# A change to a kernel

A Trainium2 kernel in raw Bass. Each change is traced through the code before it is run; then its result is given, and at the end why.

## The inputs

From the reference program:

~~~python
D_MODEL = 1024
BATCH = 1
SEQ = 512
DEPTH = 2
GRID_W = 64
CTX_LEN = 256
CHUNK = 64
GLA_HEADS = 4
GLA_DK = 64
GLA_DV = 128
GLA_GATE_RANK = 16
GLA_GATE_TAU = 16.0
ATT_Q_HEADS = 8
ATT_KV_HEADS = 2
ATT_HEAD_DIM = 64
ATT_GROUP = ATT_Q_HEADS // ATT_KV_HEADS
ROPE_AXIS_DIM = ATT_HEAD_DIM // 2
ROPE_THETA = 10000.0
Q_BLOCK = 128
HGRN_HEADS = 8
HGRN_DF = 128
HGRN_DV = D_MODEL // HGRN_HEADS
D_FF = ((8 * D_MODEL + 3 * 256 - 1) // (3 * 256)) * 256
EVEN_SIZES = (GLA_HEADS * GLA_DK, GLA_HEADS * GLA_DK, GLA_HEADS * GLA_DV, GLA_HEADS * GLA_DV, 2 * GLA_GATE_RANK,
              ATT_Q_HEADS * ATT_HEAD_DIM, ATT_KV_HEADS * ATT_HEAD_DIM, ATT_KV_HEADS * ATT_HEAD_DIM)
ODD_SIZES = (HGRN_HEADS * HGRN_DF,) * 3 + (HGRN_HEADS * HGRN_DV,) * 2
EVEN_MIX = GLA_HEADS * GLA_DV + ATT_Q_HEADS * ATT_HEAD_DIM
ODD_MIX = HGRN_HEADS * HGRN_DV
DEPTH_2 = 1
N_BRANCHES = 2
EPS = 1e-6
F32 = jnp.float32
DN_HEADS = 8
DN_DK = 128
DN_DV = 128
DN_CONV = 5
DN_CHUNK = 64
def setup_inputs(seed=0):
    out = dict(first_inputs(seed))
    for name, value in second_inputs(seed + 1).items():
        if name != "x":
            out[name + "_2"] = value
    return out
def setup_inputs(seed=0):
    import zlib
    import numpy as np
    out = dict(_drawn_inputs(seed))
    spreads = {}
    factors = {'norm_post_mix': 2.925,
     'norm_pre_ffn': 2.74,
     'norm_post_ffn': 3.254,
     'gla_b_gate': 5.496,
     'gla_out_norm': 4.129,
     'att_q_norm': 8.0,
     'att_k_norm': 8.0,
     'hgrn_lower_bounds': 8.0,
     'hgrn_out_norm': 4.314,
     'ctx_2': 3.491,
     'ada_b_2': 3.054,
     'norm1_g_2': 7.563,
     'norm2_g_2': 4.283,
     'dn_norm_g_2': 8.0,
     'q_a_norm_g_2': 8.0,
     'kv_a_norm_g_2': 8.0,
     'q_norm_g_2': 8.0,
     'k_norm_g_2': 8.0}
    for name, (base, spread) in spreads.items():
        noise = np.random.default_rng([zlib.crc32(name.encode()), seed]).standard_normal(out[name].shape)
        drawn = base * np.exp(spread * noise) if base else spread * noise
        out[name] = jnp.asarray(drawn.astype(out[name].dtype))
    for name, factor in factors.items():
        out[name] = (out[name] * factor).astype(out[name].dtype)
    return out
~~~

## The kernel

This version passes the check below. Parts that the changes do not touch are left out, as marked.

~~~python
import contextlib
import concourse.bass as bass
from concourse import mybir
F32 = mybir.dt.float32
U32 = mybir.dt.uint32
ALU = mybir.AluOpType
ACT = mybir.ActivationFunctionType
AX = mybir.AxisListType
P = 128
D = 1024
KD = D // P
CTX, LAT = 256, 512
N_TOK = CTX + LAT
TILES = N_TOK // P
CTX_TILES = CTX // P
# ... lines 16 to 53 left out
        self.sc, self.row, self.b0, self.b1 = sc, row, b0, b1
        self.w = w.rearrange("(p k) n -> p k n", p=P)
        self.bias = bias.rearrange("(a b g c) -> g a b c", a=1, b=12, g=MOD_GROUPS)
        self.mod = mod.rearrange("r (b g c) -> g r b c", b=12, g=MOD_GROUPS)
def columns(w, tiles, width=512, rows="(p k) n -> p k n", first=0, end=None):
# ... lines 59 to 61 left out
def linear(nc, tag, xT, kt, jobs, out, function, width=512, ring=3):
    jobs = list(jobs)
    tiles = max(len(job[3]) for job in jobs)
    units = [(j, i) for j, job in enumerate(jobs) for i in range(len(job[3]))]
    ends = [sum(len(job[3]) for job in jobs[:j + 1]) for j in range(len(jobs))]
    with (
        nc.sbuf_tensor(f"{tag}_w", [P, ring, kt, width], F32) as wt,
        nc.sbuf_tensor(f"{tag}_stage", [P, 2, tiles, width], F32) as stage,
        nc.psum_tensor(f"{tag}_ps", [P, 8, 512], F32) as ps,
        phase(nc, tag, f"w_in*{2 * ring}", "mm_done", "taken", "stored*2") as (block, S),
    ):
        halves = ((0, kt // 2), (kt // 2, kt))
        out_v = out.rearrange("(m p) n -> p m n", p=P)
        def store(sp, j):
            v, c, wd, its = jobs[j]
# ... lines 77 to 93 left out
        def _(pe):
            for u, (j, i) in enumerate(units):
                wd, t = jobs[j][2], jobs[j][3][i][0]
# ... lines 97 to 105 left out
        def _(act):
            for u, (j, i) in enumerate(units):
                c, wd = jobs[j][1:3]
# ... lines 109 to 124 left out
        ident = sb("ident", P)
# ... lines 126 to 131 left out
        ps = stack.enter_context(nc.psum_tensor(f"{tag}_ps", [P, 8, 512], F32))
        block, S = stack.enter_context(phase(nc, tag, "cond_in", "ident_in", f"x_in*{TILES}", f"w_in*{blocks}", "bias_in", "gain_in", "tables_in", "cond_exp", "cond_own", "cond_done",
                                             "squared", "mean_done", "root_done", "r_done", "xn_done", "turned_a", "turned_d", "taken_a", "taken_d",
                                             "mod_mm", "mod_out", "stored", "cols_in", "mul_done", "hT_a", "hT_d"))
# ... lines 136 to 236 left out
def closing(nc, tag, xT, kt, jobs, x, y, hT, ident, gate, norm, tile0=0, width=512, ring=3, before=None, token0=0, readout=None):
    mod_g, gate_at, gain = gate
    gain_n, mod_n, shift_at, scale_at = norm
    jobs = list(jobs)
    tiles = list(range(tile0, TILES))
# ... lines 242 to 248 left out
    with contextlib.ExitStack() as stack:
# ... lines 250 to 268 left out
        ps = stack.enter_context(nc.psum_tensor(f"{tag}_ps", [P, 8, 512], F32))
        block, S = stack.enter_context(phase(nc, tag, f"w_in*{2 * ring}", "gates_in", "cols_in", "before_in", "gate_done", "mul_done", "mm_done", "squared", "yg_done", "mean_done", "root_done",
                                             "r1_done", "x_done", "x_squared", "x_mean", "x_root", "r2_done", "xn_done", "turned_a", "turned_d", "taken_a", "taken_d", "head_done",
                                             "gain_o_in", "o_squared", "o_sum", "o_mean", "o_root", "o_r", "o_scaled", "o_silu", "o_gate", "o_done", "o_turned", "o_taken_a", "o_taken_d"))
# ... lines 273 to 278 left out
        order = extra + tiles
        nth = {t: n for n, t in enumerate(order)}
        @block.sync
        def _(sp):
            def weights(j):
                v, c, wd, _ = jobs[j]
# ... lines 285 to 306 left out
        def _(pe):
            def turn(t):
                n = nth[t]
                pe.wait_ge(S["xn_done"], n + 1)
                for half, (turned, taken) in enumerate(((S["turned_a"], S["taken_a"]), (S["turned_d"], S["taken_d"]))):
                    pe.wait_ge(taken, n)
                    for k in range(4):
                        mm = nc.tensor.transpose(ps[:, BANKS + half, k * P:(k + 1) * P], y[:, t, 4 * half + k::KD], ident)
                    mm.then_inc(turned, 1)
# ... lines 316 to 419 left out
        def _(dve):
# ... lines 421 to 425 left out
            def normed(t):
# ... lines 427 to 523 left out
def gate_up(nc, tag, hT, w_gate, w_up, hid, tok0, room, mod=None):
# ... lines 525 to 527 left out
    half = KD // 2
# ... lines 529 to 533 left out
    after, left = [], n_mod
# ... lines 535 to 543 left out
    with contextlib.ExitStack() as stack:
# ... lines 545 to 547 left out
        sums = room[:, 0:2 * 4 * half * P].rearrange("p (n s k f) -> p n s k f", n=2, s=4, k=half)
# ... lines 549 to 552 left out
        more = room[:, 2 * 4 * half * P:][:, 0:5 * span].rearrange("p (q n) -> p q n", q=5)
# ... lines 554 to 560 left out
        ps = stack.enter_context(nc.psum_tensor(f"{tag}_ps", [P, 8, 512], F32))
        block, S = stack.enter_context(phase(nc, tag, "w_in*4", "mod_in*2", "bias_in", "t1_done", "t2_done", "t3_done", "t4_done", "s1_done", "s3_done", "s2_done", "s4_done",
                                             "product", "p1_kept", "p2_taken", "p3_taken", "p4_taken", "p5_taken", "p6_taken", "p7_taken", "c22_made", "silu_done", "hid_made",
                                             "mod_mm", "mod_out", "mod_stored"))
        c11_made, c12_made, c21_made, c22_made = S["p2_taken"], S["p3_taken"], S["p4_taken"], S["c22_made"]
        taken = {1: S["p1_kept"], 2: S["p2_taken"], 3: S["p3_taken"], 4: S["p4_taken"], 5: S["p5_taken"], 6: S["p6_taken"], 7: S["p7_taken"]}
# ... lines 567 to 730 left out
        half = 1 << level
        same = a // (2 * half) == b // (2 * half)
# ... lines 733 to 737 left out
GLA_HEADS, GLA_DK, GLA_DV, GLA_RANK, GLA_TAU = 4, 64, 128, 16, 16.0
ATT_HEADS, ATT_KV, ATT_DH = 8, 2, 64
# ... lines 740 to 748 left out
def even_mixer(nc, tag, hT, w_in, w_gate, b_gate, o, og, second, raw, av, cst, ident):
    N, PAIRS, DK = N_TOK, GLA_HEADS // 2, GLA_DK
# ... lines 751 to 758 left out
    units, slots, dense = [], [], []
# ... lines 760 to 768 left out
        tiles = ((0, 1, 2), (3, 4))[n]
# ... lines 770 to 806 left out
        at, out = 0, {}
# ... lines 808 to 813 left out
    with contextlib.ExitStack() as stack:
# ... lines 815 to 824 left out
        bias = sb("bias", 2, PAIRS)
# ... lines 826 to 828 left out
        ps = stack.enter_context(nc.psum_tensor(f"{tag}_ps", [P, 8, 512], F32))
        block, S = stack.enter_context(phase(nc, tag, f"w_in*{ring}", "const_in", "cleared", "mm_done", "evac", "min_done", "log_done", "g_done",
                                             "a_ready", "k_ready", "k_mixed", "q_mixed", "k_scaled", "q_scaled", "t_done", "score", "placed",
                                             "turned", "kd_done", "ds_mm", "state_done", "out_mm", "o_done"))
# ... lines 833 to 865 left out
        def _(pe):
# ... lines 867 to 869 left out
            def quarter(u, q):
# ... lines 871 to 892 left out
                if what == "tokens":
                    wd = sum(c[1] for c in slots[j][3])
# ... lines 895 to 904 left out
                else:
                    pieces = (0, 1) if what == "qk" else [i - n for i in t]
# ... lines 907 to 939 left out
            def turn(p, b):
                if b == 0:
                    pe.wait_ge(S["k_scaled"], LEVELS * (p + 1))
                    pe.wait_ge(S["placed"], 32 * (p + 1))
                k2 = both(p % 2, SET_K, N)
                for n, (i, d) in enumerate(batch(b)):
                    c = turn_order[d][i]
                    mm = nc.tensor.transpose(ps[:, turn_bank[b], n * P:(n + 1) * P], k2[:, d, c * P:(c + 1) * P], ident)
                mm.then_inc(S["turned"], 1)
# ... lines 949 to 993 left out
        def _(act):
            def out(dst, src, scale=1.0):
                nc.scalar.activation(dst, src, ACT.Copy, scale=scale).then_inc(S["evac"], 1)
            def evacuate(u):
# ... lines 998 to 1000 left out
                lat, ctx = ps[:, bank, 0:LAT], ps[:, bank, 0:CTX]
# ... lines 1002 to 1085 left out
        def _(dve):
# ... lines 1087 to 1109 left out
            def scale(p, level):
# ... lines 1111 to 1169 left out
            for p in range(-1, PAIRS):
                for x, quarters in pace(p).items():
                    if p >= 0:
# ... lines 1173 to 1176 left out
                        elif x < 8:
                            scale(p, x - 1)
# ... lines 1179 to 1186 left out
            finish(PAIRS - 1)
def even_attention(nc, tag, raw, av, hT, scan, scan_gain, q_gain, k_gain, I, ident, mods, tokens):
    DH, N = ATT_DH, N_TOK
    oT = hT[:, 4:, :]
    SH = GLA_HEADS
    SW = SH * GLA_DV
    PAIRS, KEY = ATT_HEADS // 2, ATT_HEADS // 2
    scale = DH ** -0.5
    order = [2, 3, 4, 5, 0, 1]
# ... lines 1196 to 1201 stand in the diff
        for m in range(3 if t >= CTX_TILES else 1):
            jobs.append((u, m, "dve" if t >= CTX_TILES and m == 0 else "act"))
    jobs_through, dve_jobs, act_jobs = {}, {}, {}
    n_d = n_a = 0
    for n, (u, m, on) in enumerate(jobs):
        n_d += on == "dve"
        n_a += on == "act"
        jobs_through[u], dve_jobs[n], act_jobs[n] = n + 1, n_d, n_a
    jobs_of = {u: [n for n, job in enumerate(jobs) if job[0] == u] for u in range(len(units))}
    with contextlib.ExitStack() as stack:
# ... lines 1212 to 1216 left out
        swap = sb("swap", P)
        two = sb("two", 2)
# ... lines 1219 to 1221 left out
        rs = sb("rs", 5, TILES, 2)
        rk = sb("rk", P)
        tmp = sb("tmp", 2, LAT)
        st = sb("st", 2, 4, 2)
        probs = sb("probs", 2, 2, N)
# ... lines 1227 to 1229 left out
        sr = sb("scan_r", 3, TILES, SH)
        chunks = [(mod, b) for mod in mods for b in range(mod.b0, mod.b1)]
        n_mod = len(chunks)
        assert n_mod == OPENING + LOOP * PAIRS
        wm = sb("wm", 2, KD, 512)
        ot = sb("mod", n_mod, MOD_PART)
        ps = stack.enter_context(nc.psum_tensor(f"{tag}_ps", [P, 8, 512], F32))
# ... lines 1237 to 1243 stand in the diff
            for g, vec in enumerate((q_gain, k_gain)):
                for a in range(2):
                    sp.dma_start(gain[a * DH:(a + 1) * DH, g:g + 1], vec.rearrange("(p a) -> p a", a=1)).then_inc(S["const_in"], 16)
            for dst, src in ((cos, "rope_cos"), (sin, "rope_sin"), (swap, "rope_swap"), (two, "half_ones")):
                sp.dma_start(dst[:, :], I[src]).then_inc(S["const_in"], 16)
            sp.dma_start(sel[0:2 * TILES, :, :], I["pick_rows"]).then_inc(S["const_in"], 16)
            sp.dma_start(sn[:, :], over_partitions(scan_gain)).then_inc(S["const_in"], 16)
            at = 0
            for mod in mods:
                size = mod.b1 - mod.b0
                for g in range(MOD_GROUPS):
                    sp.dma_start(ot[MOD_ROWS[g], at:at + size, :], mod.bias[g][:, mod.b0:mod.b1, :].broadcast_to([2, size, MOD_PART])).then_inc(S["bias_in"], 16)
                at += size
            for m in range(n_mod):
                if m >= 2:
                    sp.wait_ge(S["mod_mm"], m - 1)
                mod, b = chunks[m]
                sp.dma_start(wm[:, m % 2, :, :], mod.w[:, :, b * 512:(b + 1) * 512]).then_inc(S["mod_in"][m % 2], 16)
                if m == 5:
                    for part, src in tokens:
                        sp.dma_start(part, src).then_inc(S["x_in"], 16)
            sp.wait_ge(S["mod_out"], n_mod)
            at = 0
            for mod in mods:
                size = mod.b1 - mod.b0
                for g in range(MOD_GROUPS):
                    sp.dma_start(mod.mod[g][:, mod.b0:mod.b1, :], ot[MOD_ROWS[g], at:at + size, :]).then_inc(S["mod_stored"], 16)
                at += size
            sp.wait_ge(S["mod_stored"], 16 * MOD_GROUPS * len(mods))
            sp.wait_ge(S["x_in"], 16 * len(tokens))
        tiles = [KEY, *range(PAIRS)]
        squares = probs[:, :, :, :].rearrange("p a b n -> p (a b n)").rearrange("p (t w) -> p t w", w=SW)
        def result(t):
# ... lines 1277 to 1288 stand in the diff
        def _(pe):
            def modulate(m, bank=7):
                mod = chunks[m][0]
                pe.wait_ge(S["mod_in"][m % 2], 16 * (m // 2 + 1))
                if bank == 7:
                    pe.wait_ge(S["mod_out"], m)
# ... lines 1295 to 1298 left out
                mm.then_inc(S["mod_mm"], 1)
# ... lines 1300 to 1306 left out
            pe.wait_ge(S["gained"], 1)
            nc.tensor.matmul(ps[:, 4, :], swap[:, :], raw[:, 0, CTX:], start=True, stop=True).then_inc(S["swapped"], 1)
# ... lines 1309 to 1311 left out
            nc.tensor.transpose(ps[0:2 * TILES, 5, 0:P], rs[:, KEY, :, :].rearrange("p c a -> p (c a)"), ident).then_inc(S["rk_turned"], 1)
            pe.wait_ge(S["rk_copied"], 1)
            for c in range(TILES):
                mm = nc.tensor.matmul(ps[:, 6 if c < CTX_TILES else 7, (c % 6 - (CTX_TILES if c >= CTX_TILES else 0)) * P:][:, 0:P], sel[0:2 * TILES, c, :], rk[0:2 * TILES, :], start=True, stop=True)
            mm.then_inc(S["rk_mm"], 1)
            modulate(2, 2)
            pe.wait_ge(S["k_scaled"], 2)
            nc.tensor.matmul(ps[:, 5, :], swap[:, :], raw[:, KEY, CTX:], start=True, stop=True).then_inc(S["swapped"], 1)
# ... lines 1320 to 1352 stand in the diff
                pe.wait_ge(S["act_taken"], act_jobs[n])
# ... lines 1354 to 1403 stand in the diff
            for n, i in enumerate(tiles):
                if n >= 2:
                    act.wait_ge(S["ss_mm"], n - 1)
                nc.scalar.activation(sq[:, n % 2, :], raw[:, i, :], ACT.Square).then_inc(S["squares"], 1)
            act.wait_ge(S["mean_done"], 1)
            nc.scalar.activation(ms[:, 1, :], ms[:, 0, :], ACT.Sqrt).then_inc(S["root_done"], 1)
            act.wait_ge(S["scan_mean"], 1)
            nc.scalar.activation(sr[:, 2, :, :], sr[:, 1, :, :], ACT.Sqrt).then_inc(S["scan_root"], 1)
            act.wait_ge(S["rk_turned"], 1)
            nc.scalar.copy(rk[0:2 * TILES, :], ps[0:2 * TILES, 5, 0:P]).then_inc(S["rk_copied"], 1)
            for t in range(TILES):
# ... lines 1415 to 1428 stand in the diff
                if u + 1 < len(units):
                    exponents(u + 1)
                if u and (u - 1) % TILES == TILES - 1:
                    store(j - 1, False)
                for n in jobs_of[u]:
                    m, on = jobs[n][1:]
                    if on == "act":
                        act.wait_ge(S["turned"], n + 1)
# ... lines 1437 to 1447 stand in the diff
        @block.gpsimd
        def _(pool):
            pool.wait_ge(S["const_in"], CONSTS)
            for t in range(TILES):
                pool.wait_ge(S["scan_silu"], t + 1)
                nc.gpsimd.tensor_tensor(out_gate(t), out_gate(t), sn[:, :].unsqueeze(1).broadcast_to([P, SH, GLA_DV]), ALU.mult).then_inc(S["scan_gate"], 1)
            for u, (j, t) in enumerate(units):
                pool.wait_ge(S["inverted"], u + 1)
                a = 0
                flat = probs[:, u % 2, a, 0:keys_of(t) * P]
                nc.gpsimd.tensor_scalar(flat, flat, st[:, u % 2, 3, a:a + 1], None, ALU.mult).then_inc(S["normed"], 1)
        @block.vector
        def _(dve):
            def modulated(m, bank):
                dve.wait_ge(S["mod_mm"], m + 1)
                if m == 0:
                    dve.wait_ge(S["bias_in"], 16 * MOD_GROUPS * len(mods))
                for g in range(MOD_GROUPS):
                    ins = nc.vector.tensor_tensor(ot[MOD_ROWS[g], m, :], ps[MOD_ROWS[g], bank, 0:MOD_PART], ot[MOD_ROWS[g], m, :], ALU.add)
                ins.then_inc(S["mod_out"], 1)
            def gained(j):
                nc.vector.tensor_scalar(raw[:, j, :], raw[:, j, :], gain[:, 0:1], None, ALU.mult).then_inc(S["gained"], 1)
            def rope(i, bank, n):
                dve.wait_ge(S["swapped"], n)
                if n > 1:
                    dve.wait_ge(S["roped"], n - 1)
                lat = raw[:, i, CTX:]
                nc.vector.tensor_tensor(tmp[:, 0, :], ps[:, bank, :], sin[:, :], ALU.mult).then_inc(S["rotated"], 1)
                nc.vector.tensor_tensor(tmp[:, 1, :], lat, cos[:, :], ALU.mult).then_inc(S["rotated"], 1)
                dve.wait_ge(S["rotated"], 2 * n)
                nc.vector.tensor_tensor(lat, tmp[:, 0, :], tmp[:, 1, :], ALU.add).then_inc(S["roped"], 1)
# ... lines 1479 to 1482 left out
                nc.vector.tensor_tensor(squares[:, t, :], scan[:, t, 0:SW], scan[:, t, 0:SW], ALU.mult).then_inc(S["scan_sq"], 1)
# ... lines 1484 to 1487 left out
                nc.vector.tensor_reduce(sr[:, 0, t, :], squares[:, t, :].rearrange("p (h f) -> p h f", h=SH), AX.X, ALU.add).then_inc(S["scan_sum"], 1)
            dve.wait_ge(S["scan_sum"], TILES)
            nc.vector.tensor_scalar(sr[:, 1, :, :], sr[:, 0, :, :], 1.0 / GLA_DV, EPS, ALU.mult, ALU.add).then_inc(S["scan_mean"], 1)
            dve.wait_ge(S["root_done"], 1)
            nc.vector.reciprocal(rs[:, :, :, :].rearrange("p i c a -> p (i c a)"), ms[:, 1, :]).then_inc(S["rs_done"], 1)
            dve.wait_ge(S["rk_mm"], 1)
            for half, (t0, t1) in enumerate(((0, CTX), (CTX, N))):
                nc.vector.scalar_tensor_tensor(raw[:, KEY, t0:t1], raw[:, KEY, t0:t1], gain[:, 1:2], ps[:, 6 + half, 0:t1 - t0] if half == 0 else ps[:, 7, 0:LAT],
                                               ALU.mult, ALU.mult).then_inc(S["k_scaled"], 1)
            dve.wait_ge(S["rs_done"], 1)
            nc.vector.tensor_scalar(rs[:, 0:PAIRS, :, :], rs[:, 0:PAIRS, :, :], scale, None, ALU.mult).then_inc(S["rs_done"], 1)
            dve.wait_ge(S["gained"], 1)
            rope(0, 4, 1)
            modulated(0, 0)
            modulated(1, 1)
            dve.wait_ge(S["k_scaled"], 2)
            rope(KEY, 5, 2)
            modulated(2, 2)
            modulated(3, 3)
            dve.wait_ge(S["rs_done"], 2)
            dve.wait_ge(S["scan_root"], 1)
            nc.vector.reciprocal(sr[:, 0, :, :], sr[:, 2, :, :]).then_inc(S["scan_r"], 1)
            dve.wait_ge(S["scan_r"], 1)
            def read_out(t):
                r = sr[:, 0, t, :].unsqueeze(2).broadcast_to([P, SH, GLA_DV])
                nc.vector.tensor_tensor(result(t), result(t), r, ALU.mult).then_inc(S["scan_scaled"], 1)
                dve.wait_ge(S["scan_scaled"], t + 1)
                dve.wait_ge(S["scan_gate"], t + 1)
                nc.vector.tensor_tensor(result(t), result(t), out_gate(t), ALU.mult).then_inc(S["scan_done"], 1)
# ... lines 1517 to 1550 stand in the diff
                        dve.wait_ge(S["turned"], n + 1)
# ... lines 1552 to 1558 stand in the diff
    F, B = 0, 1
    LATENT = TILES - CTX_TILES
    STEPS = 15
    turn_order = ((0, 1, 2, 3, 4), (1, 0, 5, 4, 3))
    batches = ((0, 2), (2, 4), (4, 5))
    levels = range(LEVELS)
# ... lines 1565 to 1570 left out
    units, slots, dense = [], [], []
# ... lines 1572 to 1607 left out
        at, out, total = 0, {}, sum(share)
# ... lines 1609 to 1614 left out
    with contextlib.ExitStack() as stack:
# ... lines 1616 to 1627 left out
        ps = stack.enter_context(nc.psum_tensor(f"{tag}_ps", [P, 8, 512], F32))
        block, S = stack.enter_context(phase(nc, tag, f"w_in*{ring}", "const_in", "top_done", "bounds_exp", "bounds_done", "mm_done", "evac", "q_done",
                                             "a_ready", "k_ready", "k_mixed", "q_mixed", "k_scaled", "q_scaled", "t_done", "score", "placed",
                                             "turned", "kd_done", "ds_mm", "state_done", "out_mm", "o_done", "own"))
        gate_out = sets[:, 0, 0:LATENT * D].rearrange("p (m d) -> p m d", m=LATENT)
        def diagonal(two, at, h, n, first=0):
# ... lines 1634 to 1669 left out
        def _(pe):
# ... lines 1671 to 1718 left out
            def turn(h, b):
                if b == 0:
                    pe.wait_ge(S["k_scaled"], LEVELS * (h + 1))
                if b == 2:
                    pe.wait_ge(S["placed"], 8 * h + 7)
                k2 = both(h % 2, SET_K, N)
                for n, (i, d) in enumerate(batch(b)):
                    c = turn_order[d][i]
                    mm = nc.tensor.transpose(ps[:, (6, 7, 4)[b], n * P:(n + 1) * P], k2[:, d, c * P:(c + 1) * P], ident)
                mm.then_inc(S["turned"], 1)
# ... lines 1729 to 1842 left out
        def _(dve):
# ... lines 1844 to 1849 left out
            dve.sem_inc(S["top_done"], 1)
# ... lines 1851 to 1867 left out
            def scale(h, level):
# ... lines 1869 to 1950 left out
def even_block(nc, I, hT, mix, x, cst, ident, mods, tokens):
    with (
        nc.sbuf_tensor("even_raw", [P, 5, N_TOK], F32) as raw,
        nc.sbuf_tensor("even_av", [P, TILES, ATT_KV * ATT_DH], F32) as av,
# ... lines 1955 to 1959 left out
def feed_forward(nc, tag, x, hT, y, ident, I, layer, mod, later, norm, tile0, before=None):
    with nc.sbuf_tensor(f"{tag}_hid", [P, DFF // P, N_TOK - tile0 * P], F32) as hid:
# ... lines 1962 to 1964 left out
def pair_rows(w):
    half = P // 2
    heads = w[GLA_HEADS * GLA_DV:, :].rearrange("(a j p) n -> a p j n", a=2, p=half)
    scan = w[0:GLA_HEADS * GLA_DV, :].rearrange("(k p) n -> p k n", p=P)
    return ((slice(0, P), scan),), ((slice(0, half), heads[0]), (slice(half, P), heads[1]))
def first_block(nc, I, x, hT, mix, cst, ident, sc, mod2):
# ... lines 1971 to 1983 left out
    with nc.sbuf_tensor("hgrn_sets", [P, 2, 3 * LAT + 4 * N_TOK], F32) as sets:
# ... lines 1985 to 1991 left out
def rope_tables():
    import numpy as np
    half = ATT_DH // 2
    inv = np.float32(10000.0) ** (-np.arange(0, half, 2, dtype=np.float32) / np.float32(half))
    row, col = np.divmod(np.arange(LAT), 64)
    ang = np.concatenate([row.astype(np.float32)[:, None] * inv, col.astype(np.float32)[:, None] * inv], -1)
    ang = np.tile(np.repeat(ang, 2, axis=1).T, (2, 1))
    swap = np.zeros((P, P), np.float32)
    even = np.arange(0, P, 2)
    swap[even + 1, even], swap[even, even + 1] = -1.0, 1.0
    two = np.zeros((P, 2), np.float32)
# ... lines 2003 to 2010 left out
MLA_HEADS, Q_RANK, KV_RANK, NOPE, ROPE, MLA_DV = 8, 384, 256, 128, 64, 128
MLA_DH = NOPE + ROPE
# ... lines 2013 to 2022 left out
def delta_mixer(nc, tag, hT, w_in, taps, a_log, dt_bias, o, o_out, spare, cst, ident):
    H, N = DN_HEADS, N_TOK
# ... lines 2025 to 2036 left out
        at = c * P + (GAP if c >= CTX_TILES else 0)
# ... lines 2038 to 2048 left out
    before, last_in = {}, {}
    for job in sides:
        before[job] = sorted({last_in[b] for b in side_banks[job[0]] if b in last_in}, key=side_n.get)
        last_in.update({b: job for b in side_banks[job[0]]})
    with contextlib.ExitStack() as stack:
# ... lines 2054 to 2075 left out
        qk = sb("qk", 2, 2, LATENT, P)
# ... lines 2077 to 2098 left out
        wd = room[:, 4 * P:8 * P].rearrange("p (a d v) -> p a d v", a=2, d=2)
        w = room[:, 8 * P:16 * P].rearrange("p (d c v) -> p d c v", d=2, c=LATENT)
        ps = stack.enter_context(nc.psum_tensor(f"{tag}_ps", [P, 8, 512], F32))
        block, S = stack.enter_context(phase(nc, tag, "const_in", "ab_in", "w_in*6", "ab_mm", "ab_out", "gates", "gates_act", "g_done", "sums_mm", "sums_exp", "neg_done",
                                             "side", "y_mm", "d_mm", "dt_mm", "ks_mm", "tr_mm", "su_mm", "o_mm",
                                             "padded", "raw", "tap0", "k_silu", "k_sq", "v_silu", "q_silu", "q_sq", "k_turned", "dec_out", "z_start", "y_out", "wd_out", "w_out", "to_out",
                                             "k_root", "q_root",
                                             "conv", "z_cp", "r_done", "w_cp", "w_start", "kk_out", "mt_done", "qk_out", "ssq_out", "ssk_out", "v_scaled", "b_done", "q_scaled", "rho", "s_done",
                                             "o_half", "o_done", "w_ident", "lt_done", "rhs_done", "b_wide", "qk_masked", "t_done", "stored"))
# ... lines 2108 to 2320 left out
        def _(act):
            def raw(what, h):
# ... lines 2323 to 2629 left out
def mla(nc, tag, hT, w_in, w_uq, w_ukv, q_a_gain, kv_a_gain, q_gain, k_gain, spare, v, cst_room, I, ident):
    H, N, PAIRS = MLA_HEADS, N_TOK, MLA_HEADS // 2
    LATENT = TILES - CTX_TILES
    scale = MLA_DH ** -0.5
# ... lines 2634 to 2636 left out
    with contextlib.ExitStack() as stack:
# ... lines 2638 to 2642 left out
        probs = sb("probs", 2, 2, N)
# ... lines 2644 to 2652 left out
        st = sb("st", 2, 4, 2)
# ... lines 2654 to 2662 left out
        swap, RT = cst_room[:, 0:P], cst_room[:, P:P + N]
        oT = hT
# ... lines 2665 to 2711 left out
        def scores_of(a):
            return ps[:, 2 * a:2 * a + 2, 0:N // 2]
# ... lines 2714 to 2720 left out
        def _(pe):
# ... lines 2722 to 2855 left out
            def qk(u):
                i, t = unit_list[u]
                if u:
                    pe.wait_ge(S["exp_done"], 2 * u)
                tok = slice((t - CTX_TILES) * P, (t - CTX_TILES + 1) * P)
                for a in (1, 0):
                    for half in range(2):
                        keys = slice(half * N // 2, (half + 1) * N // 2)
                        nc.tensor.matmul(ps[:, 2 * a + half, 0:N // 2], qn[:, 2 * i + a, tok], kn[:, 2 * i + a, keys], start=True, stop=False)
                for half in range(2):
                    keys = slice(half * N // 2, (half + 1) * N // 2)
                    for a in (1, 0):
                        rows = slice(a * ROPE, (a + 1) * ROPE)
                        mm = nc.tensor.matmul(ps[:, 2 * a + half, 0:N // 2], qp[rows, i, tok], kp[rows, i, keys], start=False, stop=True)
                        if half:
                            mm.then_inc(S["scores"], 1)
            def turn(u):
                for m in range(JOBS):
                    n = JOBS * u + m
                    if m == 0:
                        pe.wait_ge(S["b_normed"], u + 1)
                    if m == 1:
                        pe.wait_ge(S["normed"], u + 1)
                    if n >= 2:
                        pe.wait_ge(*taken_by(n - 2))
                    for q in range(4):
                        b, kt = divmod(4 * m + q, TILES)
                        mm = nc.tensor.transpose(ps[:, 4 + n % 2, q * P:(q + 1) * P], probs[:, u % 2, 1 - b, kt * P:(kt + 1) * P], ident)
                    mm.then_inc(S["turned"], 1)
            def values(i):
                n = JOBS * LATENT * (i + 1) - 1
                pe.wait_ge(*taken_by(n))
                pe.wait_ge(*taken_by(n - 2))
                for a in (1, 0):
                    if i:
                        pe.wait_ge(S["stored"], 2 * (i - 1) + (2 - a))
                    h = 2 * i + a
                    for kt in range(TILES):
                        mm = nc.tensor.matmul(ps[:, 6 + a, :], v[:, kt, h * P:(h + 1) * P], pT[:, (1 - a) * TILES + kt, :], start=kt == 0, stop=kt == TILES - 1)
                    mm.then_inc(S["pv_done"], 1)
# ... lines 2896 to 2989 left out
        def _(dve):
# ... lines 2991 to 3019 left out
            def rope(lat, bank, n):
                dve.wait_ge(S["swapped"], n)
                nc.vector.tensor_tensor(tmp[:, 0, :], ps[:, bank, :], sin[:, :], ALU.mult).then_inc(S["rotated"], 1)
                count[0] += 1
                own(nc.vector.tensor_tensor(tmp[:, 1, :], lat, cos[:, :], ALU.mult))
                nc.vector.tensor_tensor(lat, tmp[:, 0, :], tmp[:, 1, :], ALU.add).then_inc(S["q_roped"], 1)
                dve.wait_ge(S["q_roped"], n)
# ... lines 3027 to 3079 left out
            def highest(u):
                i, t = unit_list[u]
                c = t - CTX_TILES
                s = st[:, u % 2, :, :]
                if u >= 2:
                    dve.wait_ge(S["normed"], u - 1)
                for a in (1, 0):
                    dve.wait_ge(S["scores"], 2 * u + (2 - a))
                    nc.vector.tensor_reduce(s[:, 0, a:a + 1], scores_of(a), AX.XY, ALU.max).then_inc(S["top_done"], 1)
                    dve.wait_ge(S["top_done"], 2 * u + (2 - a))
                    r = sm[:, 5, c * H + 2 * i + a:c * H + 2 * i + a + 1]
                    nc.vector.scalar_tensor_tensor(s[:, 1, a:a + 1], s[:, 0, a:a + 1], -1.0, r, ALU.mult, ALU.mult).then_inc(S["max_done"], 1)
# ... lines 3092 to 3250 left out
def quarter_tables():
# ... lines 3252 to 3257 left out
    swap = np.zeros((P, P), np.float32)
# ... lines 3259 to 3265 left out
def route(nc, tag, hT, I, cst, ones, slot_iota, pick, pick_gateT, gated, load):
    tiles = TILES - CTX_TILES
    E = EXPERTS
    with contextlib.ExitStack() as stack:
# ... lines 3270 to 3276 left out
        taken = sb("taken", tiles, E)
# ... lines 3278 to 3363 left out
def experts(nc, tag, x, x_hat, pick, pick_gateT, gain, mod, w_gate, w_up, w_down, ident, ring, load, piece_in, pool, xs, hid, hidT, out):
# ... lines 3365 to 3368 left out
    pieces = 2 * (KD + len(rows))
# ... lines 3370 to 3389 left out
    with (
        nc.sbuf_tensor(f"{tag}_cols", [P, 3, KD], F32) as cols,
        nc.sbuf_tensor(f"{tag}_mul", [P, KD], F32) as mul,
        nc.sbuf_tensor(f"{tag}_gate", [P, D], F32) as gate,
# ... lines 3394 to 3626 left out
def program(nc, I, out):
    mod2 = nc.dram_tensor("mod2", (2, 6 * D), F32).ap()
    with (
        nc.sbuf_tensor("x_sb", [P, TILES, D], F32) as x,
        nc.sbuf_tensor("room", [P, 2 * TILES * D], F32) as room,
        nc.sbuf_tensor("conditions", [P, 4, KD], F32) as sc,
    ):
        hT = room[:, 0:TILES * D].rearrange("p (k t) -> p k t", k=KD)
        mix = room[:, TILES * D:].rearrange("p (m d) -> p m d", d=D)
        with nc.sbuf_tensor("cst", [P, N_TABLES, P], F32) as cst:
# ... lines 3637 to 3665 left out
~~~

## The check

Each version is built for the chip and then run in the instruction-level simulator with its race detector on. The run must end, and the outputs must be finite and agree with the reference within bounds. A version can fail by a data race, a semaphore race, a deadlock, NaN or inf, wrong values, a read of memory that it has not written, or a refusal by the build. The simulator fills memory that was never written with NaN and refuses most reads of bytes that still belong to an earlier tile. The race detector takes semaphore waits and drains, with what follows from them, as order. Queue order serves between TensorE's matmuls and transposes, except in the row-tile case below; on another engine it does not order a compute instruction's write after an earlier compute instruction's read, whatever the distance. It also counts as data races, when nothing orders them, two engines on one PSUM bank and 32-partition quadrant, reads included; two matmuls from different row tiles of one tiling mode into one bank and quadrant; and two Pool instructions in which different Q7 cores both read or both write the same 16 partitions, the cores being counted from each operand's start partition. A wait on an engine's compute instruction covers its earlier compute instructions. Most reads of SBUF or PSUM bytes last written under another tensor's name are refused, padding included.

## Change 1, to the kernel above

~~~diff
--- before.py
+++ after.py
@@ -1196,6 +1196,7 @@
     units = [(j, t) for j in range(PAIRS) for t in order]
     LAT_UNITS = TILES - CTX_TILES
     OPENING, LOOP = 4, 4
+    TURN, OTHER = 6, 7
     MOD_AT = (0, 1, 3, 4)
     jobs = []
     for u, (j, t) in enumerate(units):
@@ -1237,7 +1238,7 @@
         block, S = stack.enter_context(phase(nc, tag, "const_in", "squares", "ss_mm", "mean_done", "root_done", "rs_done", "rk_turned", "rk_copied", "rk_mm",
                                              "k_scaled", "gained", "swapped", "roped", "scores", "max_done", "exp_done", "normed", "b_normed", "turned",
                                              "dve_taken", "act_taken", "pv_done", "stored", "inverted", "rotated", "top_done",
-                                             "scan_sq", "scan_sum", "scan_mean", "scan_root", "scan_r", "scan_silu", "scan_gate", "scan_scaled", "scan_done", "scan_turned", "scan_taken", "mod_in*2", "bias_in", "mod_mm", "mod_out", "mod_stored", "x_in"))
+                                             "scan_sq", "scan_sum", "scan_mean", "scan_root", "scan_r", "scan_silu", "scan_gate", "scan_scaled", "scan_done", "scan_turned", "scan_taken", "mod_in*2", "bias_in", "mod_mm", "mod_out", "mod_stored", "x_in", "half_bank"))
         CONSTS = 16 * (4 + 6)
         @block.sync
         def _(sp):
@@ -1277,12 +1278,10 @@
             return scan[:, t, 0:SW].rearrange("p (h f) -> p h f", h=SH)
         def out_gate(t):
             return scan[:, t, SW:].rearrange("p (h f) -> p h f", h=SH)
-        def scores_of(a, t):
-            return ps[:, 2 * a:2 * a + 2, 0:N // 2] if t >= CTX_TILES else ps[:, 2 * a, 0:CTX]
+        def scores_of(u, a, k0, k1):
+            return ps[:, 3 * (u % 2):3 * (u % 2) + 3, :].rearrange("p b n -> p (b n)")[:, a * N + k0:a * N + k1]
         def probs_of(u, a, t):
-            if t >= CTX_TILES:
-                return probs[:, u % 2, a, :].rearrange("p (b k) -> p b k", b=2)
-            return probs[:, u % 2, a, 0:CTX]
+            return probs[:, u % 2, a, 0:keys_of(t) * P]
         def keys_of(t):
             return TILES if t >= CTX_TILES else CTX_TILES
         @block.tensor
@@ -1320,33 +1319,35 @@
             modulate(3, 3)
             def qk(u):
                 j, t = units[u]
-                if u:
-                    pe.wait_ge(S["exp_done"], 2 * u)
+                if u >= 2:
+                    pe.wait_ge(S["exp_done"], 2 * (u - 1))
                 if t == order[0]:
                     pe.wait_ge(S["roped"], 2 if j == 0 else j + 2)
-                for half in range(2 if t >= CTX_TILES else 1):
-                    wd = N // 2 if t >= CTX_TILES else CTX
-                    for a in range(2):
-                        rows = slice(a * DH, (a + 1) * DH)
-                        mm = nc.tensor.matmul(ps[:, 2 * a + half, 0:wd], raw[rows, j, t * P:(t + 1) * P], raw[rows, KEY, half * wd:(half + 1) * wd], start=True, stop=True)
-                        if half == (1 if t >= CTX_TILES else 0):
-                            mm.then_inc(S["scores"], 1)
-            def turn(u):
+                pieces = ((0, LAT, N), (1, CTX, N), (0, 0, LAT), (1, 0, CTX)) if t >= CTX_TILES else ((0, 0, CTX), (1, 0, CTX))
+                for n, (a, k0, k1) in enumerate(pieces):
+                    rows = slice(a * DH, (a + 1) * DH)
+                    if n == 3:
+                        pe.wait_ge(S["half_bank"], LAT_UNITS * j + order.index(t) + 1)
+                    mm = nc.tensor.matmul(scores_of(u, a, k0, k1), raw[rows, j, t * P:(t + 1) * P], raw[rows, KEY, k0:k1], start=True, stop=True)
+                    if n == 0 and len(pieces) == 4:
+                        mm.then_inc(S["half_bank"], 1)
+                    if n >= len(pieces) - 2:
+                        mm.then_inc(S["scores"], 1)
+            def turn(u, n):
                 j, t = units[u]
                 n_keys = keys_of(t)
-                for n in jobs_of[u]:
-                    m = jobs[n][1]
-                    if m == 0:
-                        pe.wait_ge(S["b_normed"], u + 1)
-                    if m == 1 or t < CTX_TILES:
-                        pe.wait_ge(S["normed"], u + 1)
-                    if n >= 2:
-                        on = jobs[n - 2][2]
-                        pe.wait_ge(S[f"{on}_taken"], (dve_jobs if on == "dve" else act_jobs)[n - 2])
-                    for i in range(4):
-                        b, kt = divmod(4 * m + i, n_keys)
-                        mm = nc.tensor.transpose(ps[:, 4 + n % 2, i * P:(i + 1) * P], probs[:, u % 2, 1 - b, kt * P:(kt + 1) * P], ident)
-                    mm.then_inc(S["turned"], 1)
+                m = jobs[n][1]
+                if m == 0:
+                    pe.wait_ge(S["b_normed"], u + 1)
+                if m == 1 or t < CTX_TILES:
+                    pe.wait_ge(S["normed"], u + 1)
+                if n:
+                    on = jobs[n - 1][2]
+                    pe.wait_ge(S[f"{on}_taken"], (dve_jobs if on == "dve" else act_jobs)[n - 1])
+                for i in range(4):
+                    b, kt = divmod(4 * m + i, n_keys)
+                    mm = nc.tensor.transpose(ps[:, TURN, i * P:(i + 1) * P], probs[:, u % 2, 1 - b, kt * P:(kt + 1) * P], ident)
+                mm.then_inc(S["turned"], 1)
             def taken(u):
                 n = jobs_of[u][-1]
                 pe.wait_ge(S["dve_taken"], dve_jobs[n])
@@ -1354,50 +1355,50 @@
             def values(j, lat):
                 if j:
                     pe.wait_ge(S["stored"], 2 * j)
+                pe.wait_ge(S["mod_out"], OPENING + LOOP * j + (3 if lat else 4))
                 n_keys = TILES if lat else CTX_TILES
                 for kt in range(n_keys):
                     for a in range(2):
                         rows = slice(a * DH, (a + 1) * DH)
                         src = (pT if lat else pTc)[:, (1 - a) * n_keys + kt, :]
-                        mm = nc.tensor.matmul(ps[rows, 6 if lat else 7, 0:LAT if lat else CTX], av[:, kt, rows], src, start=kt == 0, stop=kt == n_keys - 1)
+                        mm = nc.tensor.matmul(ps[rows, OTHER, 0:LAT if lat else CTX], av[:, kt, rows], src, start=kt == 0, stop=kt == n_keys - 1)
                 mm.then_inc(S["pv_done"], 1)
             def turn_scan(t):
                 pe.wait_ge(S["scan_done"], t + 1)
-                if t % 2 == 0 and t:
-                    pe.wait_ge(S["stored"], t - 1)
-                pe.wait_ge(S["scan_taken"], t)
                 for k in range(SH):
-                    mm = nc.tensor.transpose(ps[:, 6, k * P:(k + 1) * P], scan[:, t, k * P:(k + 1) * P], ident)
+                    mm = nc.tensor.transpose(ps[:, TURN, k * P:(k + 1) * P], scan[:, t, k * P:(k + 1) * P], ident)
                 mm.then_inc(S["scan_turned"], 1)
             pe.wait_ge(S["roped"], 2)
             pe.wait_ge(S["mod_out"], OPENING)
             qk(0)
+            qk(1)
             for u, (j, t) in enumerate(units):
                 at = u % TILES
-                if u + 1 < len(units):
-                    qk(u + 1)
+                if at in (2, 4) and j < TILES // 2:
+                    pe.wait_ge(S["scan_taken"], 2 * j + at // 2)
+                for n in jobs_of[u]:
+                    turn(u, n)
+                    if n == jobs_of[u][0] and u + 2 < len(units):
+                        qk(u + 2)
                 if at == 2 and j + 1 < PAIRS:
                     pe.wait_ge(S["gained"], j + 2)
                     pe.wait_ge(S["mod_out"], OPENING + LOOP * j + 2)
-                    nc.tensor.matmul(ps[:, 7, :], swap[:, :], raw[:, j + 1, CTX:], start=True, stop=True).then_inc(S["swapped"], 1)
-                turn(u)
+                    nc.tensor.matmul(ps[:, OTHER, :], swap[:, :], raw[:, j + 1, CTX:], start=True, stop=True).then_inc(S["swapped"], 1)
                 if at in (1, 3) and j < TILES // 2:
+                    taken(u)
                     turn_scan(2 * j + at // 2)
                 if at == 0 and j:
                     pe.wait_ge(S["stored"], 2 * j)
                 if at == 3 and j + 1 < PAIRS:
                     pe.wait_ge(S["roped"], j + 3)
+                if at == LAT_UNITS:
+                    taken(u - 1)
+                    values(j, True)
+                    pe.wait_ge(S["stored"], 2 * j + 1)
                 if at in MOD_AT:
                     modulate(OPENING + LOOP * j + MOD_AT.index(at))
-                if at == LAT_UNITS:
-                    taken(u - 1)
-                    pe.wait_ge(S["scan_taken"], min(2 * j + 2, TILES))
-                    values(j, True)
                 if at == TILES - 1:
-                    if j + 1 < PAIRS:
-                        pe.wait_ge(S["roped"], j + 3)
                     taken(u)
-                    pe.wait_ge(S["mod_out"], OPENING + LOOP * (j + 1))
                     values(j, False)
         @block.scalar
         def _(act):
@@ -1415,14 +1416,14 @@
                 nc.scalar.activation(out_gate(t), out_gate(t), ACT.Silu).then_inc(S["scan_silu"], 1)
             def store(j, lat):
                 act.wait_ge(S["pv_done"], 2 * j + (1 if lat else 2))
-                nc.scalar.copy(oT[:, j, CTX:] if lat else oT[:, j, 0:CTX], ps[:, 6, :] if lat else ps[:, 7, 0:CTX]).then_inc(S["stored"], 1)
+                nc.scalar.copy(oT[:, j, CTX:] if lat else oT[:, j, 0:CTX], ps[:, OTHER, :] if lat else ps[:, OTHER, 0:CTX]).then_inc(S["stored"], 1)
             def exponents(u):
                 j, t = units[u]
                 for a in (1, 0):
-                    act.wait_ge(S["max_done"], 2 * u + (2 - a))
+                    act.wait_ge(S["max_done"], 2 * u + 2)
                     if u >= 2:
                         act.wait_ge(S["turned"], jobs_through[u - 2])
-                    nc.scalar.activation(probs_of(u, a, t), scores_of(a, t), ACT.Exp, bias=st[:, u % 2, 1, a:a + 1], scale=rs[:, j, t, a:a + 1],
+                    nc.scalar.activation(probs_of(u, a, t), scores_of(u, a, 0, keys_of(t) * P), ACT.Exp, bias=st[:, u % 2, 1, a:a + 1], scale=rs[:, j, t, a:a + 1],
                                          accum_out=st[:, u % 2, 2, a:a + 1]).then_inc(S["exp_done"], 1)
             exponents(0)
             for u, (j, t) in enumerate(units):
@@ -1437,11 +1438,11 @@
                         if j:
                             act.wait_ge(S["pv_done"], 2 * j - (1 if t >= CTX_TILES else 0))
                         dst = pT[:, 4 * m:4 * m + 4, (t - CTX_TILES) * P:(t - CTX_TILES + 1) * P] if t >= CTX_TILES else pTc[:, :, t * P:(t + 1) * P]
-                        nc.scalar.copy(dst, ps[:, 4 + n % 2, :].rearrange("p (i q) -> p i q", i=4)).then_inc(S["act_taken"], 1)
+                        nc.scalar.copy(dst, ps[:, TURN, :].rearrange("p (i q) -> p i q", i=4)).then_inc(S["act_taken"], 1)
                 if u % TILES in (1, 3) and j < TILES // 2:
                     r = 2 * j + u % TILES // 2
                     act.wait_ge(S["scan_turned"], r + 1)
-                    nc.scalar.copy(hT[:, 0:SH, r * P:(r + 1) * P], ps[:, 6, :].rearrange("p (k q) -> p k q", k=SH)).then_inc(S["scan_taken"], 1)
+                    nc.scalar.copy(hT[:, 0:SH, r * P:(r + 1) * P], ps[:, TURN, :].rearrange("p (k q) -> p k q", k=SH)).then_inc(S["scan_taken"], 1)
                 if u % TILES == LAT_UNITS:
                     store(j, True)
             store(PAIRS - 1, False)
@@ -1517,34 +1518,30 @@
             def highest(u):
                 j, t = units[u]
                 s = st[:, u % 2, :, :]
-                if u >= 2:
-                    dve.wait_ge(S["normed"], u - 1)
                 for a in (1, 0):
-                    dve.wait_ge(S["scores"], 2 * u + a + 1)
-                    nc.vector.tensor_reduce(s[:, 0, a:a + 1], scores_of(a, t), AX.XY if t >= CTX_TILES else AX.X, ALU.max).then_inc(S["top_done"], 1)
+                    dve.wait_ge(S["scores"], 2 * u + 2)
+                    nc.vector.tensor_reduce(s[:, 0, a:a + 1], scores_of(u, a, 0, keys_of(t) * P), AX.X, ALU.max).then_inc(S["top_done"], 1)
                     dve.wait_ge(S["top_done"], 2 * u + (2 - a))
                     nc.vector.scalar_tensor_tensor(s[:, 1, a:a + 1], s[:, 0, a:a + 1], -1.0, rs[:, j, t, a:a + 1], ALU.mult, ALU.mult).then_inc(S["max_done"], 1)
             highest(0)
             for u, (j, t) in enumerate(units):
                 s = st[:, u % 2, :, :]
                 at = u % TILES
+                if u + 1 < len(units):
+                    highest(u + 1)
                 dve.wait_ge(S["exp_done"], 2 * u + 2)
+                if u >= 2:
+                    dve.wait_ge(S["normed"], u - 1)
                 nc.vector.reciprocal(s[:, 3, :], s[:, 2, :]).then_inc(S["inverted"], 1)
                 dve.wait_ge(S["inverted"], u + 1)
                 flat = probs[:, u % 2, 1, 0:keys_of(t) * P]
                 nc.vector.tensor_scalar(flat, flat, s[:, 3, 1:2], None, ALU.mult).then_inc(S["b_normed"], 1)
-                if u + 1 < len(units):
-                    highest(u + 1)
                 if u < TILES:
                     read_out(u)
                 if at - 1 in MOD_AT:
-                    modulated(OPENING + LOOP * j + MOD_AT.index(at - 1), 7)
-                if j + 1 < PAIRS:
-                    if at == 1:
-                        gained(j + 1)
-                    if at == 2:
-                        dve.wait_ge(S["gained"], j + 2)
-                        rope(j + 1, 7, j + 3)
+                    modulated(OPENING + LOOP * j + MOD_AT.index(at - 1), OTHER)
+                if j + 1 < PAIRS and at == 1:
+                    gained(j + 1)
                 for n in jobs_of[u]:
                     m, on = jobs[n][1:]
                     if on == "dve":
@@ -1552,7 +1549,10 @@
                         if j:
                             dve.wait_ge(S["pv_done"], 2 * j - 1)
                         nc.vector.tensor_copy(pT[:, 4 * m:4 * m + 4, (t - CTX_TILES) * P:(t - CTX_TILES + 1) * P],
-                                              ps[:, 4 + n % 2, :].rearrange("p (i q) -> p i q", i=4)).then_inc(S["dve_taken"], 1)
+                                              ps[:, TURN, :].rearrange("p (i q) -> p i q", i=4)).then_inc(S["dve_taken"], 1)
+                if j + 1 < PAIRS and at == 2:
+                    dve.wait_ge(S["gained"], j + 2)
+                    rope(j + 1, OTHER, j + 3)
 HGRN_HEADS = 8
 def odd_mixer(nc, tag, hT, w_in, bounds, o, sets, spare, cst, ident):
     H, N = HGRN_HEADS, N_TOK
~~~

### Trace

1. Inventory, in diff order.
   - Constants: `TURN, OTHER = 6, 7`.
   - Semaphores: `half_bank` is added.
   - `scores_of(u, a, k0, k1)`: three banks per unit parity, 0-2 or 3-5, viewed flat. `probs_of` becomes a flat slice.
   - `qk`: waits `exp_done` at 2(u-1), and issues four pieces (latent) or two (context).
   - `turn(u, n)`: one job at a time, all in bank 6, waiting for job n-1.
   - `values`, `turn_scan`: banks 7 and 6, with changed waits.
   - PE loop: `qk(1)` up front, `qk(u + 2)` after a unit's first job, swap matmul into bank 7 after the turns, and new `taken`, `scan_taken` and `stored` waits.
   - ACT: `store` reads bank 7, `exponents` waits for both maxima, and job and scan copies read bank 6.
   - DVE: `highest(u + 1)` moves to the top, the `normed` wait moves before the reciprocal, and `rope` moves after the job copies.

2. Shapes of the scores. N=768. Head 0 has columns 0-767 and head 1 has 768-1535. Latent pieces: (0,512,768) is bank 1 lower half; (1,256,768) is columns 1024-1535, bank 2; (0,0,512) is bank 0; (1,0,256) is columns 768-1023, bank 1 upper half. None crosses a bank. Context pieces are columns 0-255 (bank 0) and 768-1023 (bank 1). The reads span two banks; the Trainium skill says under advanced engine details that trn2 can read several PSUM banks in one instruction. Reduction over `AX.X` of [128, 768] covers the row. Legal.

3. Do row tiles 0-63 and 64-127 meet in bank 1? Pieces 0 and 3 do. Piece 0 increments `half_bank`; piece 3 waits for `LAT_UNITS * j + order.index(t) + 1`. For j=0 that is 1,2,3,4; j=1, 5..8; j=3 ends at 16. Latent units are first in `order`, and each adds one, so the wait means this unit's piece 0 finished. Piece 3's `start=True` clears written bits of bank 1, but piece 0 is already a complete group, so its data stays.

4. Reuse of a score set. `qk(u)` waits `exp_done >= 2(u-1)`, units 0..u-2 complete. Their exps waited `max_done >= 2(u-2)+2`, and each max follows its reduce through `top_done`. So both PSUM readers are past. Within a unit, can ACT on head 1 and DVE on head 0 share bank 1? `act.wait_ge(S["max_done"], 2 * u + 2)` for both heads rules it out. PE against DVE: `dve.wait_ge(S["scores"], 2 * u + 2)` means all pieces; the last two increment, and PE completes in order.

5. First use. Banks 0-3 held modulate results, banks 4 and 5 rope inputs. Before `qk(0)` PE waits `roped` 2 and `mod_out` 4. Rope reads precede `roped`, and DVE's wait on `k_scaled` 2 precedes rope(KEY), which also frees banks 6 and 7. Thus `qk(1)` in banks 3-5 is clean.

6. `st` columns. `highest(u+1)` writes columns 0 and 1 of the slot of u-1 before the `exp_done` 2u+2 wait. Who read column 1? exp(u-1). DVE waited `exp_done` 2u in iteration u-1, and exp(u-1) itself waited `max_done` 2u, covering the read of column 0. The removed `normed` wait guarded column 3, which `highest` never writes. The reciprocal writes column 3 after `normed >= u-1`, covering Pool on u-2. DVE's own read of column 3 for u-2 is `b_normed` u-1, then `turned`, exp(u), `exp_done` 2u+2: ordered. Column 2 rewritten by exp(u+2) waits for `max_done` of u+2, which DVE issues after reciprocal(u).

7. `probs` slot: exp(u) waits `turned` at `jobs_through[u-2]`. Those transposes waited `b_normed` and `normed`; a context unit's single m=0 job waits both.

8. Bank 6. Job n waits for the taker of n-1: n=1 waits `dve_taken` 1, n=3 waits `act_taken` 2. Scan transposes: at=1 and at=3 call `taken(u)` first. Next job after one: at=2 waits `scan_taken` 2j+1, at=4 waits 2j+2; for j=2 these are 5 and 6. Scans run only for j<3, as do the waits. The removed `stored` wait in `turn_scan` belonged to sharing with values, and bank 6 no longer has that use; the removed `scan_taken` wait guarded ACT's copy of the previous scan tile, which the waits at at=2 and at=4 now cover.

9. Bank 7 for pair j:
   - at 0: `stored` 2j, then modulate index 0.
   - at 1: `mod_out` m, index 1.
   - at 2: `mod_out` 4+4j+2, swap.
   - at 3: `roped` j+3, index 2.
   - at 4: values waits `mod_out` 4+4j+3; then `stored` 2j+1, index 3.
   - at 5: values waits `mod_out` 4+4j+4; its output is read by store before `stored` 2j+2, awaited at the next at 0.
   For j=3 there is no swap, and modulate waits `mod_out` itself. The two halves in `values` are column tiles over all 128 contraction rows and different quadrants, so the start flags do not interfere. Lines 1295-1298 of modulate are left out, unchanged.

10. Deadlock, first trips. DVE iteration 0: highest(1) needs `scores` 4, issued before the loop. ACT gives `exp_done` 2, `b_normed` 1 follows, PE turns job 0, then qk(2) with `exp_done` 2. DVE copies job 0; ACT does exp(1) (`max_done` 4) and copies jobs 1 and 2. PE modulates 4. DVE iteration 1: highest(2) has its scores; `modulated(4)` gives `mod_out` 5; `gained(1)`; job 3 copied. PE: `taken(1)`, scan 0 (`scan_done` 1 came from `read_out(0)`), modulate 5.

11. Unit 2: is rope waiting for a swap behind a turn? DVE does modulated(5) (`mod_out` 6), then copies job 6, and only then rope(1,7,3). PE's later jobs need that copy, then the swap, so the new order runs through. `roped` 3 then releases at=3 and qk(6), issued at u=4.

12. Unit 4: PE turns the context job, waits `mod_out` 7 (DVE iteration 4, from the at=3 matmul), runs values, waits `stored` 1. ACT before that store needs exp(5): highest(5) in DVE iteration 4 has scores from PE iteration 3. Closed. At u=5, DVE highest(6) has scores from u=4. At u=6, ACT needs `max_done` 16, whose scores(7) came at u=5; then store, `stored` 2. No circle. Last trips: u=22 and 23 issue no qk; PE ends with values(3, False), and ACT's final store matches `pv_done` 8.

13. pT overwrites still wait `pv_done` 2j-1, pTc `pv_done` 2j. `values` is preceded by `taken(u-1)` or `taken(u)`. raw[j+1] is changed at at=1-2 and first read by qk after `roped` j+3. Data and mathematics are unchanged.

14. Weighing: no fault is found. The riskiest access is the second row tile's write into the shared middle bank, closed by the `half_bank` wait and, for readers, by the two-head waits. The version is expected to pass; residual doubt lies in left-out lines.

Verdict before the run: it passes the check (chance of passing: 88 in 100).

### Result

The version passed the check. It also gave the right result on a Trainium2 chip.

## Why change 1 passed

A near version failed with a data race:

~~~text
PsumBankConflict: PSUM bank conflict (core 0): PE WRITE(att0_ps) and the earlier PE WRITE(att0_ps) both use PSUM bank 1, partitions 0-31, and nothing orders them: the earlier instruction is PE instruction #974 and engine PE is only synchronized with PE instructions through #971. PSUM collision: two Tensor Engine matmuls from different row tiles (stationary operands at SBUF partitions 0 and 64, tiling mode 64x128) write the same PSUM bank quadrant (partitions 0-127 and 0-127) without ordering. The PE array runs different row tiles of one tiling mode concurrently; on trn2 this is NRT error 1004 (PSUM_COLLISION) at 4 or more fp32 columns per matmul and silently wrong sums at 1-2 columns.
[cut]
~~~

From that version to this one:

~~~diff
--- before.py
+++ after.py
@@ -1239,5 +1239,5 @@
                                              "k_scaled", "gained", "swapped", "roped", "scores", "max_done", "exp_done", "normed", "b_normed", "turned",
                                              "dve_taken", "act_taken", "pv_done", "stored", "inverted", "rotated", "top_done",
-                                             "scan_sq", "scan_sum", "scan_mean", "scan_root", "scan_r", "scan_silu", "scan_gate", "scan_scaled", "scan_done", "scan_turned", "scan_taken", "mod_in*2", "bias_in", "mod_mm", "mod_out", "mod_stored", "x_in"))
+                                             "scan_sq", "scan_sum", "scan_mean", "scan_root", "scan_r", "scan_silu", "scan_gate", "scan_scaled", "scan_done", "scan_turned", "scan_taken", "mod_in*2", "bias_in", "mod_mm", "mod_out", "mod_stored", "x_in", "half_bank"))
         CONSTS = 16 * (4 + 6)
         @block.sync
@@ -1324,8 +1324,12 @@
                 if t == order[0]:
                     pe.wait_ge(S["roped"], 2 if j == 0 else j + 2)
-                pieces = ((0, 0, LAT), (1, CTX, N), (0, LAT, N), (1, 0, CTX)) if t >= CTX_TILES else ((0, 0, CTX), (1, 0, CTX))
+                pieces = ((0, LAT, N), (1, CTX, N), (0, 0, LAT), (1, 0, CTX)) if t >= CTX_TILES else ((0, 0, CTX), (1, 0, CTX))
                 for n, (a, k0, k1) in enumerate(pieces):
                     rows = slice(a * DH, (a + 1) * DH)
+                    if n == 3:
+                        pe.wait_ge(S["half_bank"], LAT_UNITS * j + order.index(t) + 1)
                     mm = nc.tensor.matmul(scores_of(u, a, k0, k1), raw[rows, j, t * P:(t + 1) * P], raw[rows, KEY, k0:k1], start=True, stop=True)
+                    if n == 0 and len(pieces) == 4:
+                        mm.then_inc(S["half_bank"], 1)
                     if n >= len(pieces) - 2:
                         mm.then_inc(S["scores"], 1)
~~~

With three banks per unit, `scores_of` lets both heads share the middle bank: head 0 ends in columns 512 to 767 and head 1 begins in columns 768 to 1023. The stationary operands start at partitions 0 and 64, so these are different row tiles writing one bank and its quadrants. Disjoint columns do not help.

The near version issued `(0, LAT, N)` and `(1, 0, CTX)` as third and fourth pieces with no wait between them. Its message names two writes from row tiles 0 and 64 to bank 1. It numbers the earlier one #974, with PE synchronized only through #971. The pair is likely those two pieces, since the other two fill banks 0 and 2 alone.

Here `(0, LAT, N)` is piece 0 and increments `half_bank`. Before piece 3, PE waits for `LAT_UNITS * j + order.index(t) + 1`: 1 for the first latent unit, 16 for the last, exactly this unit's piece 0. Context units place head 0 in bank 0 and head 1 in bank 1, so they need no such wait. Reuse of the set two units later waits for `exp_done` at `2 * (u - 1)`.

The rule, that TensorE queue order does not serve between two matmuls from different row tiles of one tiling mode into one bank and quadrant, comes from the check's text and the message. The Trainium skill's page on PSUM agrees and reports error 1004 or silently wrong sums. This version also gave the right result on a chip; the near version on a chip is not run.

The trace in hindsight. The forecast was right. Step 3 decided it: it asked whether the two row tiles meet in bank 1 and closed that with the `half_bank` counts 1 to 4, 5 to 8, and 16 at the end, which recount correctly. Step 3 passed over context units, whose bank 1 holds only head 1. Step 9 marked the inside of `modulate` as left out and unchanged; step 14 put its remaining doubt in unseen lines. The pass settles these for the simulator, and the chip run gave the right result. The deadlock walk in steps 10 to 12 is also borne out: the run ended.

To carry over. When a new PSUM layout lets matmuls of one tiling mode with stationary operands at different start partitions write one bank and quadrant, look for a completion wait or an explicit drain between those matmuls on TensorE itself, and recount a wait's value for every trip; disjoint columns and queue order do not protect them.
